# A change to a kernel

A Trainium2 kernel in Tile. Each change is traced through the code before it is run; then its result is given, and at the end why.

## The inputs

From the reference program:

~~~python
D_MODEL = 1024
BATCH = 1
SEQ = 1024
DEPTH = 1
DEC_BATCH = 1
DEC_SEQ = 32
PAST_LEN = 128
CHUNK = 64
N_PAST_CHUNKS = 8
ATT_HEADS = 8
ATT_HEAD_DIM = 64
ATT_WIDTH = ATT_HEADS * ATT_HEAD_DIM
MAX_REL = 256
REL_SIZE = MAX_REL + CHUNK
M_HEADS = 4
M_HEAD_DIM = 128
M_WIDTH = M_HEADS * M_HEAD_DIM
CONV_W = 4
D_FF = -(-8 * D_MODEL // (3 * 256)) * 256
IN_WIDTH = 3 * ATT_WIDTH + 4 * M_WIDTH + 2 * M_HEADS + 2 * D_MODEL
EPS = 1e-6
NEG = -1e30
kernel_name = 'hybrid_stream_bandattn_mlstm_step'
_drawn_inputs = setup_inputs
def setup_inputs(seed: int = 0) -> dict:
    key = jax.random.key(seed)
    ks = jax.random.split(key, 32)
    f32 = jnp.float32
    D = D_MODEL
    def nrm(k, shape, scale):
        return jax.random.normal(k, shape, f32) * scale
    pc = min(N_PAST_CHUNKS * CHUNK, PAST_LEN)
    b_if = jnp.concatenate([
        nrm(ks[14], (DEPTH, M_HEADS), 0.1),
        jnp.linspace(3.0, 6.0, M_HEADS, dtype=f32)[None, :] + nrm(ks[15], (DEPTH, M_HEADS), 0.1),
    ], axis=-1)
    return {
        'x_prompt': nrm(ks[0], (BATCH, SEQ, D), 1.0),
        'x_sample': nrm(ks[1], (DEC_BATCH, DEC_SEQ, D), 1.0),
        'cache_k': nrm(ks[2], (DEPTH, DEC_BATCH, pc, ATT_HEADS, ATT_HEAD_DIM), 1.0),
        'cache_v': nrm(ks[3], (DEPTH, DEC_BATCH, pc, ATT_HEADS, ATT_HEAD_DIM), 1.0),
        'state_conv': nrm(ks[4], (DEPTH, DEC_BATCH, CONV_W - 1, 2 * M_WIDTH), 1.0),
        'state_C': nrm(ks[5], (DEPTH, DEC_BATCH, M_HEADS, M_HEAD_DIM, M_HEAD_DIM), 1.0),
        'state_n': nrm(ks[6], (DEPTH, DEC_BATCH, M_HEADS, M_HEAD_DIM), 1.0),
        'state_m': nrm(ks[7], (DEPTH, DEC_BATCH, M_HEADS), 1.0),
        'c_prompt': nrm(ks[8], (BATCH, D), 1.0),
        'c_sample': nrm(ks[9], (DEC_BATCH, D), 1.0),
        'w_ada': nrm(ks[10], (DEPTH, D, 6 * D), 0.5 * D ** -0.5),
        'b_ada': nrm(ks[11], (DEPTH, 6 * D), 0.02),
        'g_mix': 1.0 + nrm(ks[12], (DEPTH, D), 0.02),
        'w_in': nrm(ks[13], (DEPTH, D, IN_WIDTH), D ** -0.5),
        'b_if': b_if,
        'conv_w': nrm(ks[16], (DEPTH, CONV_W, 2 * M_WIDTH), CONV_W ** -0.5),
        'conv_b': nrm(ks[17], (DEPTH, 2 * M_WIDTH), 0.02),
        'rel_bias': nrm(ks[18], (DEPTH, ATT_HEADS, REL_SIZE), 0.5),
        'mh_gain': 1.0 + nrm(ks[19], (DEPTH, M_WIDTH), 0.02),
        'w_br_att': nrm(ks[20], (DEPTH, ATT_WIDTH, D), ATT_WIDTH ** -0.5),
        'w_br_mlstm': nrm(ks[21], (DEPTH, M_WIDTH, D), M_WIDTH ** -0.5),
        'w_out': nrm(ks[22], (DEPTH, D, D), D ** -0.5),
        'g_ffn': 1.0 + nrm(ks[23], (DEPTH, D), 0.02),
        'w_gate_up': nrm(ks[24], (DEPTH, D, 2 * D_FF), D ** -0.5),
        'w_down': nrm(ks[25], (DEPTH, D_FF, D), D_FF ** -0.5),
        'g_final': 1.0 + nrm(ks[26], (D,), 0.02),
    }
def setup_inputs(seed=0):
    import zlib
    import numpy as np
    out = dict(_drawn_inputs(seed))
    spreads = {}
    factors = {'cache_k': 3.1, 'rel_bias': 4.908, 'mh_gain': 28.668, 'g_ffn': 8.0, 'g_final': 7.47}
    for name, (base, spread) in spreads.items():
        noise = np.random.default_rng([zlib.crc32(name.encode()), seed]).standard_normal(out[name].shape)
        drawn = base * np.exp(spread * noise) if base else spread * noise
        out[name] = jnp.asarray(drawn.astype(out[name].dtype))
    for name, factor in factors.items():
        out[name] = (out[name] * factor).astype(out[name].dtype)
    return out
~~~

## The kernel

This version passes the check below. Parts that the changes do not touch are left out, as marked.

~~~python
from contextlib import ExitStack
import concourse.bass as bass
import concourse.tile as tile
from concourse import mybir
from concourse.masks import make_identity
from concourse._compat import with_exitstack
F32 = mybir.dt.float32
F32R = mybir.dt.float32r
BF16 = mybir.dt.bfloat16
AF = mybir.ActivationFunctionType
ALU = mybir.AluOpType
ENG = mybir.EngineType
PSUM = bass.MemoryType.PSUM
DRAM = bass.MemoryType.DRAM
P = 128
D = 1024
S = 1024
TS = 32
T = S + TS
NT = 352
TILES = [(0, NT), (NT, 2 * NT), (2 * NT, 3 * NT)]
KD = D // P
H = 8
DH = 64
# ... lines 25 to 27 left out
EPS = 1e-6
# ... lines 29 to 31 left out
NB = 9
NC = NB * MH
QA, KA, VA, QM, KM, VM, OM, GT, GA, GM = 0, 512, 1024, 1536, 2048, 2560, 3072, 3584, 3592, 4616
R_ADA, R_GMIX, R_GFFN, R_GAIN, R_CW, R_CB, R_C = 0, 48, 56, 64, 68, 100, 108
PASSES = ((0, 0), (1, 0), (0, 1))
ROWS = ((slice(0, DH), slice(DH, P)), (slice(DH, P), slice(0, DH)))
def col_segments(lo, hi):
    out = []
    if lo < S:
        out.append((0, lo, min(hi, S)))
    if hi > S:
        out.append((1, max(lo, S), hi))
    return out
class Weights:
    def __init__(self):
        self.blocks = []
        self.loaded = self.split_n = self.done = 0
        self.ahead = 2
# ... lines 50 to 52 left out
    def advance(self):
        blocks = self.blocks
        n = len(blocks)
        while self.done < n and blocks[self.done][2] == 0:
            self.done += 1
        while True:
            room = self.split_n < min(n, self.done + self.ahead) and self.split_n < self.loaded - (self.loaded < n)
            if room and blocks[self.split_n] is self.hold:
                return
            if room and sum(x[4] for x in blocks[self.done:self.split_n + 1]) <= 4:
                x = blocks[self.split_n]
                x[3] = x[1](x[3])
                self.split_n += 1
            elif self.loaded < min(n, self.split_n + 3):
                x = blocks[self.loaded]
                x[3] = x[0]()
                self.loaded += 1
            else:
                return
    def load(self, n):
        while self.loaded < n:
            x = self.blocks[self.loaded]
            x[3] = x[0]()
            self.loaded += 1
    def use(self, w):
        self.advance()
        assert any(w is x for x in self.blocks[self.done:self.split_n])
# ... lines 80 to 82 left out
class Side:
# ... lines 84 to 97 left out
    def tick(self):
        for job in list(self.jobs):
            job[2] += job[1]
            while job[2] >= 1.0 and job in self.jobs:
                job[2] -= 1.0
                self.step(job)
    def drain(self, job):
        while job in self.jobs:
            self.step(job)
    def flush(self, n=1 << 30):
        while self.later and n:
            self.later.pop(0)()
            n -= 1
@with_exitstack
# ... lines 112 to 118 stand in the diff
    dbg=None,
):
# ... lines 121 to 128 stand in the diff
    wraw = ctx.enter_context(tc.tile_pool(name="wraw", bufs=3))
    wsp = ctx.enter_context(tc.tile_pool(name="wsp", bufs=4))
    tmp = ctx.enter_context(tc.tile_pool(name="tmp", bufs=4))
    dr = ctx.enter_context(tc.tile_pool(name="scratch", bufs=1, space=DRAM))
# ... lines 133 to 139 left out
    def nm(s):
        uid[0] += 1
        return f"{s}_{uid[0]}"
    def slot(shape, dt=F32):
        return slots.tile(shape, dt, tag="s", name=nm("s"))
    def tmpt(shape=(P, T), dt=F32):
        return tmp.tile(list(shape), dt, tag="t", name=nm("t"))
    def mmt():
        return mm.tile([P, 512], F32, tag="mm", name=nm("mm"))
    def ps_s():
        return ps.tile([P, 1024], F32, tag="S", name=nm("psS"))
    def ps_t():
        return ps.tile([P, 1024], F32, tag="PT", name=nm("psT"))
    def ps_v():
        return ps.tile([P, 512], F32, tag="pv", name=nm("psV"))
    def f(ap):
        return ap.bitcast(F32)
    side = Side()
    W = Weights()
    ident = cp.tile([P, P], F32, name="ident")
    make_identity(nc, ident)
    ones = cp.tile([P, 2], F32, name="ones")
# ... lines 162 to 183 stand in the diff
        at, i = base, 0
        while i < len(widths):
            pt = mmt()
            o, start = 0, at
            while i < len(widths) and o + widths[i] <= 512:
                n = widths[i]
                pe.transpose(pt[:, o:o + n], col[:n, i:i + 1].to_broadcast([n, P]), ident[:n, :n])
                o += n
# ... lines 192 to 324 stand in the diff
        act.activation(dst[:, 0], src, AF.Copy)
        eng.tensor_tensor(dst[:, 1], src, f(dst[:, 0]), op=ALU.subtract)
    def weight(parts, nk, uses=3, home=None):
        def load():
            raw = wraw.tile([P, KD, P], F32, tag="wraw", name=nm("wraw"))
            k = 0
            for src in parts:
                n = src.shape[0] // P
                sp.dma_start(raw[:, k:k + n], src.rearrange("(k p) c -> p k c", p=P))
                k += n
            return raw
        def split(raw):
            if home is slots:
                t = slot([P, 2, KD, P], F32R)
# ... lines 339 to 345 left out
        return [load, split, uses, None, 0 if home is slots else -(-nk // 4)]
    def unit(w, w0, xt, lo, hi, last=True):
        wt = W.use(w)
        pt = mmt()
        n = len(xt)
        for k in range(n):
            for q, (a, b) in enumerate(PASSES):
                pe.matmul(pt[:, :hi - lo], wt[(w0 + k) // 4][:, a, (w0 + k) % 4], xt[k][:, b, lo:hi],
                          start=(k == 0 and q == 0), stop=(k == n - 1 and q == 2))
            if k % 2 == 0 and k:
                side.flush(1)
            if k % 2 == 1:
                side.tick()
        if last:
# ... lines 360 to 428 stand in the diff
    ap_ = att_cm.__enter__()
    ya_d = dr.tile([4, P, T], F32, name="ya_d")
    rb_d = dr.tile([H, P, FLEN], F32, name="rb_d")
    g_d = dr.tile([16, P, T], F32, name="g_d")
    m_d = dr.tile([NC, P], F32, name="m_d")
    def w_cols(c0, home=None):
        return weight([w_in[:, c0:c0 + P]], KD, 3, home)
    plan = []
    att_q, att_k, att_v, vst_t, kf_t, vf_t = {}, {}, {}, {}, {}, {}
    def k_block(hp):
        w = w_cols(KA + hp * P)
        def run():
            kt = att_k[hp] = slot([P, 2, T], F32R)
            kf = ap_.tile([P, T - 512], F32, tag="kf", name=nm("kf"), bufs=1)
            for lo, hi, pt in units(w):
# ... lines 444 to 454 left out
        run.w = w
        return run
    def sample_tail(src, out, hp):
        pt = mmt()
# ... lines 459 to 467 left out
    def v_block(hp):
        w = w_cols(VA + hp * P)
        def run():
# ... lines 471 to 480 left out
        run.w = w
        return run
    def split_heads(dst, src, eng=None):
        hi, lo = (dst[:, :, :, 0], dst[:, :, :, 1]) if len(dst.shape) == 5 else (dst[:, :, 0], dst[:, :, 1])
# ... lines 485 to 488 left out
        dve.tensor_tensor(lo, src, f(hi), op=ALU.subtract)
# ... lines 490 to 492 left out
        pt = mmt()
# ... lines 494 to 499 left out
    def v_sample(hp, vf):
        vst = vst_t[hp] = ap_.tile([TS, 2, 2, DH], F32R, tag="vst", name=nm("vst"))
        stg = sample_tail(vf[:, S:T], new_v_s, hp)
        split_heads(vst, stg.rearrange("p (h d) -> p h d", h=2), dve)
    def low_queries(hp, lo, hi):
        for hh, (u, v) in enumerate(ROWS):
            dve.tensor_tensor(q_low[0][u, hh, lo:hi], q_raw[hp][u, lo:hi], f(att_q[hp][u, hh, lo:hi]), op=ALU.subtract)
    def q_block(hp):
        w = w_cols(QA + hp * P, None if hp else slots)
        def run():
            qt = att_q[hp] = slot([P, 2, T], F32R)
            raw = q_raw[hp] = tmpt()
            if hp == 0:
                ada_load(0)
                ql = slot([P, 2, T], F32R)
# ... lines 515 to 522 stand in the diff
                for hh, (u, v) in enumerate(ROWS):
                    pool.tensor_scalar(qt[v, hh, lo:hi], f(qt[u, hh, lo:hi]), 1.0, 1.0, op0=ALU.mult, op1=ALU.mult)
                if hp == 0:
                    low_queries(hp, lo, hi)
        run.w = w
        return run
    def gate_block(g, j):
        w = w_cols((GA, GM)[g] + j * P)
        def run():
            raw = tmpt()
            for lo, hi in TILES:
                pt = unit(w, 0, hs, lo, hi)
                act.activation(raw[:, lo:hi], pt, AF.Copy)
            sp.dma_start(g_d[2 * j + g], raw)
        run.w = w
        return run
    ckv_t = []
# ... lines 540 to 547 left out
    def cache_kv(ckv):
        t = slot([P, 2, 2, 512], F32R)
        cv = t[:, 0].rearrange("p s c -> p (s c)").rearrange("p (h s d) -> p h s d", s=2, d=DH)
        ck = t[:, 1].rearrange("p s (g t) -> p s g t", g=4)
        k4 = ckv[:, 0].rearrange("p (g t) -> p g t", g=4)
        for hh, (u, v) in enumerate(ROWS):
            act.activation(ck[u, hh], k4[u], AF.Copy)
        for hh, (u, v) in enumerate(ROWS):
            dve.tensor_tensor(ck[v, hh], k4[u], f(ck[u, hh]), op=ALU.subtract)
        split_heads(cv, ckv[:, 1].rearrange("p (h d) -> p h d", d=DH), dve)
        ckv_t.extend([ck, cv])
    def rel_bias_tile(h):
        bt = ap_.tile([P, WIN], F32, tag="bias", name=nm("bias"))
        base = rb_d[h]
        sp.dma_start(bt, bass.AP(base.tensor, base.offset + 127, [[FLEN - 1, P], [1, WIN]]))
        pool.memset(bt[0:64, 576:640], -BIG)
# ... lines 564 to 571 stand in the diff
        yield
        yaT = tmpt()
        bts = {}
        yps = {}
        def scores(it):
# ... lines 577 to 581 left out
            st = ap_.tile([P, WIN], F32, tag="st", name=nm("st"), bufs=3)
            mx = ap_.tile([P, 4], F32, tag="mx", name=nm("mx"), bufs=4)
            if qi < 8:
# ... lines 585 to 588 left out
                for o, a, b in parts:
                    for i, x in enumerate((qt, ql)):
                        pe.matmul(sc[:, o:o + b - a], x[:, hh, q0:q0 + P], kt[:, hh, k0 + a:k0 + b],
                                  start=(i == 0), stop=(i == 1))
                so, bi, sv = st[:, :w], bt[:, WIN - w:], sc[:, :w]
                if len(parts) == 2:
                    so = so.rearrange("p (a b) -> p a b", a=2)
# ... lines 596 to 602 stand in the diff
                so, bi, sv = st[:n, :w], bt[:n, 384:384 + w], sc[:n, :w]
            dve.tensor_tensor_reduce(so, sv, bi, -1.0, 3.0e38, ALU.add, ALU.min, mx[:n, 1:2])
            act.activation(st[:n, :w], st[:n, :w], AF.Exp, bias=mx[:n, 1:2], scale=-1.0, accum_out=mx[:n, 2:3])
# ... lines 606 to 609 left out
        def transposed(st, n, w):
            pT = ps_t()
            pv = ap_.tile([P, 2, WIN], F32R, tag="pT", name=nm("pT"))
            if n == P:
                for b in range(w // P):
                    pe.transpose(pT[:, b * P:(b + 1) * P], st[:, b * P:(b + 1) * P], ident)
                cuts = [(P, 0, w)]
            else:
                pe.transpose(pT[:, :TS], st[:TS, :P], ident[:TS, :TS])
                pe.transpose(pT[:TS, TS:2 * TS], st[:TS, P:w], ident[:TS, :TS])
                cuts = [(P, 0, TS), (TS, TS, 2 * TS)]
            for m, a, b in cuts:
                act.activation(pv[:m, 0, a:b], pT[:m, a:b], AF.Copy)
            return pT, pv, cuts
        def low_part(pT, pv, cuts):
            for m, a, b in cuts:
# ... lines 626 to 631 stand in the diff
            yp = yps[0]
            if qi < 8:
                i, c, a = 2, P, (qi - 1) * P
                kb0 = max(0, qi * P - 512) // P
                yo = yp[:, (qi % 2) * 256:(qi % 2 + 1) * 256]
                terms = [(vt[:, kb0 + b, hh], pv[:, :, b * P:(b + 1) * P]) for b in range(w // P)]
            else:
                i, c, a = 1, TS, S
                yo = yp[:, :2 * TS]
                terms = [(cv[:, 2 * hp + hh], pv[:, :, :TS]), (vst[:, hh], pv[:TS, :, TS:2 * TS])]
            for b, (v, p) in enumerate(terms):
# ... lines 643 to 695 left out
    def vm_block(pr):
        wd = 256 + (8 if pr == 0 else 0)
        def load():
            raw = slot([P, KD, 264])
            sp.dma_start(raw[:, :, :256],
                         w_in[:, VM + pr * 256:VM + (pr + 1) * 256].rearrange("(k p) c -> p k c", p=P))
            if pr == 0:
                sp.dma_start(raw[:, :, 256:264], w_in[:, GT:GT + 8].rearrange("(k p) c -> p k c", p=P))
            return raw
# ... lines 705 to 713 left out
        def run():
# ... lines 715 to 737 left out
        run.w = w
# ... lines 739 to 747 left out
        act.activation(z, z, AF.Exp, scale=-1.0)
# ... lines 749 to 771 left out
        pt = mmt()
# ... lines 773 to 783 left out
        pt = mmt()
# ... lines 785 to 795 left out
        pt = mmt()
# ... lines 797 to 815 left out
        pt = mmt()
# ... lines 817 to 822 left out
        act.activation(WI, M, AF.Exp, bias=mcol[:, 0:1], scale=-1.0)
        yield
        dve.tensor_tensor(EN, M, bT, op=ALU.add)
        act.activation(EN, EN, AF.Exp, scale=-1.0)
        act.activation(WS, cT, AF.Exp, bias=mcol[:, 1:2])
# ... lines 828 to 834 left out
        pt = mmt()
# ... lines 836 to 855 left out
        run.w = w
# ... lines 857 to 908 left out
            Wt = mp.tile([P, 2, P], F32, tag="W", name=nm("W"), bufs=3)
# ... lines 910 to 955 left out
            sq = mp.tile([P, P], F32, tag="sq", name=nm("sq"))
# ... lines 957 to 995 left out
        return gp.tile([P, 512], F32, tag="wa", name=nm("wa"), bufs=2)
# ... lines 997 to 1003 left out
        junk = gp.tile([P, 512], BF16, tag="junk", name="junk", bufs=1)
        sums = gp.tile([P, 2, 4, 2, KD], F32, tag="sums", name="sums", bufs=1)
        for half in range(2):
# ... lines 1007 to 1023 left out
        bias = cols[:, r0:r0 + 4 * KD].rearrange("p (v j) -> p v j", v=4)
# ... lines 1025 to 1039 left out
        run.w = w
        return run
    def branch_operands():
# ... lines 1043 to 1054 left out
        for b in range(4):
            raw = tmpt()
# ... lines 1057 to 1067 left out
    gates = [(g, j) for j in range(KD) for g in range(2)]
# ... lines 1069 to 1091 left out
    segs = [
# ... lines 1093 to 1103 left out
    for _, blocks, _, _ in segs:
        for run in blocks:
            W.add(run.w)
    class Seven:
        def __init__(self, src):
            self.s = {}
            raw = {}
            def load(c):
                raw[c] = wraw.tile([P, KD, P], F32, tag="wraw", name=nm("wraw"))
                sp.dma_start(raw[c], src(c).rearrange("(k p) c -> p k c", p=P))
# ... lines 1114 to 1144 left out
    class Fifteen:
# ... lines 1146 to 1169 left out
        def load(self, i):
            if i == 3:
                self.raw[i] = hk_pool[0].tile([P, 4, P], F32, tag="spare", name=nm("spare"))
                return
            if i == 2 and hk_pool:
                raw = hk_pool[0].tile([P, KD, P], F32, tag="raw", name=nm("raw"))
            else:
                raw = wraw.tile([P, KD, P], F32, tag="wraw", name=nm("wraw"))
            self.raw[i] = raw
            sp.dma_start(raw, self.rows[i].rearrange("(k p) c -> p k c", p=P))
# ... lines 1180 to 1200 left out
    def last_blocks(src):
        raw = []
        def load():
            raw.append(wraw.tile([P, KD, P], F32, tag="wraw", name=nm("wraw")))
            sp.dma_start(raw[0], src.rearrange("(k p) c -> p k c", p=P))
# ... lines 1206 to 1227 left out
    KP = NF - NSEVEN * KD
# ... lines 1229 to 1233 left out
    for w in w_merge + w_o[0] + w_o[1] + [w for ws in w_f for w in ws]:
        W.add(w)
    for x in fifteen:
        for w in x.blocks:
            W.add(w)
    for w in w_last[0] + w_last[1] + w_d0:
        W.add(w)
    prev = None
    for x in seven_d[0] + seven_d[1]:
        for i, w in enumerate(x.blocks[:6]):
            W.add(w)
            if i == 3 and prev:
                W.add(prev.blocks[6])
        prev = x
# ... lines 1248 to 1264 stand in the diff
        job = None
        if i == 1:
            ada = side.start(ada_rest(), ADA_STEPS, 495)
        if gen is not None:
            ticks = sum(4 * run.w[2] for run in blocks)
            delay = 13 if i >= 5 else 0
            job = side.start(gen(), steps, ticks - delay - 4, delay)
        for run in blocks:
            run()
# ... lines 1274 to 1280 left out
    def x2_tile(dt=F32):
        return x2p.tile([P, 2, T], dt, tag="x2", name=nm("x2"), bufs=4)
    xq = [x2_tile() for _ in range(4)]
    x2 = [xq[j % 4][:, j // 4] for j in range(KD)]
# ... lines 1285 to 1290 left out
    open_sl()
    merged = []
    for j in range(KD):
# ... lines 1294 to 1300 stand in the diff
            act.activation(ga[:, lo:hi], ga[:, lo:hi], AF.Sigmoid)
            pm = unit(w_merge[j], 4, ym, lo, hi, False)
            dve.tensor_tensor(gm[:, lo:hi], pm, gm[:, lo:hi], op=ALU.mult)
            pa = unit(w_merge[j], 0, ya, lo, hi)
# ... lines 1305 to 1308 left out
    ss, rb2 = tmpt(), tmpt()
    sq_last = {}
    h2 = []
    def third_tile():
        return sl_pool[0].tile([P, NT], F32, tag="sl", name=nm("sl"))
    def statistics(lo, hi):
        subs = [(a, min(a + P, hi)) for a in range(lo, hi, P)]
        pt = ps_v()
        rs = sl_pool[0].tile([P, 2, 4], F32, tag="rs", name=nm("rs"), bufs=2)
        dve.memset(rs[:, 0], 1.0)
        sq = sq_last[lo]
# ... lines 1320 to 1331 left out
        for i, (lo, hi) in enumerate(tiles):
# ... lines 1333 to 1370 left out
    def pipelined(items):
        last = []
        for sums, dst, src in items:
# ... lines 1374 to 1377 left out
        for _ in range(2):
            last.append((None, None))
            yield from parts_of(last)
    def parts_of(last):
        if last[-2:-1] and last[-2][0] is not None:
            dst, src = last[-2]
            act.activation(dst[:, 0], src, AF.Copy)
        if last[-3:-2] and last[-3][0] is not None:
            dst, src = last[-3]
# ... lines 1387 to 1389 left out
    late = {}
# ... lines 1391 to 1444 left out
        lo, hi = t
# ... lines 1446 to 1450 left out
        lo, hi = t
# ... lines 1452 to 1454 left out
    for pi, tiles in enumerate(parts):
        if pi == 1:
            job = side.start(second_norm(parts[0]), 15, 50)
        for j in range(KD):
            for lo, hi in tiles:
# ... lines 1460 to 1465 left out
                else:
                    sq = third_tile()
# ... lines 1468 to 1480 left out
    W.ahead = 4
# ... lines 1482 to 1489 left out
    for fb in range(2, NPLAIN):
        at = tmpt()
# ... lines 1492 to 1526 left out
        first = set()
# ... lines 1528 to 1574 left out
        for _ in range(2):
# ... lines 1576 to 1580 left out
        a0 = Act(fb, g0)
# ... lines 1582 to 1592 left out
    x2 = [xq[j % 4][:, j // 4] for j in range(KD)]
    cut = TILES[2][0]
    BEFORE = 12
    FIRST = BEFORE + 3 * KD
# ... lines 1597 to 1616 left out
        def subtract(dst, x, y, at=work_at):
# ... lines 1618 to 1644 left out
        at = FIRST + 28
# ... lines 1646 to 1669 left out
    def beside(units=2):
        through[0] += 1
        run_steps(units)
    at = tmpt()
    for c in range(2):
        a0, a1, d = w_last[c]
        outs = []
        acc = bank()
        times(a0, FORMS[8], acc, stop=False)
# ... lines 1679 to 1683 left out
        times(a0, FORMS[11], acc, stop=False)
# ... lines 1685 to 1692 left out
        last = third_tile()
        act.activation(last, x, AF.Copy)
        dve.tensor_tensor(last, last, y, op=ALU.subtract)
# ... lines 1696 to 1703 left out
    for _ in range(3):
# ... lines 1705 to 1720 left out
    def seven_down(x, g, c1, c2, prev):
        b, o = iter(x.blocks), operands[g]
        c11, c12, c21, c22 = (c[:, thirds[i]] for c in (c1, c2) for i in range(2))
        def product(name, acc=None):
            acc = times(next(b), o[name], bank() if acc is None else acc, onto=acc is not None)
            beside(1 + through[0] % 2)
            return acc
# ... lines 1728 to 1742 left out
    last = None
    for g in range(NSEVEN):
        for j in range(4):
            last = seven_down(seven_d[g][j], g, cs[j], cs[j + 4], last)
    last()
    class Finish:
# ... lines 1749 to 1765 left out
        def scale(self):
# ... lines 1767 to 1780 left out
    class End:
# ... lines 1782 to 1787 left out
        def take(self, j0, j1, part):
            for i, (a, b) in enumerate(self.cuts):
# ... lines 1790 to 1793 left out
                act.activation(self.ys[i][:n, j0 * P:j1 * P], py[:n, (j0 - 4 * h) * P:(j1 - 4 * h) * P], AF.Square,
                               scale=D ** -0.5, accum_out=self.st[:n, part, i:i + 1])
        def ahead(self):
# ... lines 1797 to 1803 left out
        def last(self):
# ... lines 1805 to 1817 left out
    def finish_some(ranges):
# ... lines 1819 to 1822 left out
        last = None
        for a, b in ranges:
# ... lines 1825 to 1829 left out
            last = x
# ... lines 1831 to 1835 left out
    for j in range(KD):
        if j == KD - 1:
            side.drain(job)
            end = End()
        acc = bank()
        for w, (k0, k1) in zip(w_d1[j], chunks):
            wt = W.use(w)
            for k in range(k0, k1):
                while steps and (min(k + 4, NF - 1), 2) not in piece_of:
                    steps.pop(0)[2]()
                for q, (u, v) in enumerate(PASSES):
# ... lines 1847 to 1850 left out
            W.used(w)
            if j == KD - 1 and k0 == 0:
                end.ahead()
        while steps:
            steps.pop(0)[2]()
        for c, a, b in col_segments(cut, T):
            dve.scalar_tensor_tensor(x2[j][:, a:b], acc[:, a - cut:b - cut], gt2[:, c, j:j + 1], x2[j][:, a:b],
                                     op0=ALU.mult, op1=ALU.add)
    end.last()
    close_sl()
# ... lines 1861 to 1867 stand in the diff
_OUTS = [(1, S, D), (1, TS, D), (4, P, 512), _V, (P, 3, KD), (1, 1, MH, P, P), (1, 1, MH, P), (1, 1, MH),
         (4, P, TS), (1, 1, TS, H, DH), (P, 3, KD), (1, 1, MH, P, P), (1, 1, MH, P), (1, 1, MH)]
def kernel(**inputs):
    import numpy as _np
# ... lines 1872 to 1877 left out
    for name in _INS:
        if name == "params":
            a = _np.concatenate([_np.asarray(inputs[n]).reshape(-1, P) for n in _PARAMS]).T
        elif name == "c_rows":
# ... lines 1882 to 1891 stand in the diff
            a = a.reshape(P, 4, P).transpose(2, 1, 0).reshape(P, 512)
        if name == "state_conv":
            a = a.reshape(24, P).T
        a = _np.ascontiguousarray(a)
        arrays[f"in_{name}_dram"] = a
        args.append(nc.dram_tensor(f"in_{name}_dram", a.shape, _mybir.dt.from_np(a.dtype), kind="ExternalInput").ap())
    for i, shape in enumerate(_OUTS):
        args.append(nc.dram_tensor(f"out_{i}_dram", shape, F32, kind="ExternalOutput").ap())
# ... lines 1900 to 1903 left out
    for i in (2, 8):
        outs[i] = _np.ascontiguousarray(outs[i].transpose(2, 0, 1)).reshape(1, 1, -1, H, DH)
# ... lines 1906 to 1908 left out
~~~

## The check

Each version is built for the chip and then run in the instruction-level simulator with its race detector on. The run must end, and the outputs must be finite and agree with the reference within bounds. A version can fail by a data race, a semaphore race, a deadlock, NaN or inf, wrong values, a read of memory that it has not written, or a refusal by the build. The simulator fills memory that was never written with NaN and refuses most reads of bytes that still belong to an earlier tile. Tile gives a tile its slot at its first write; tiles of one tag take their slots in the order in which the code first writes them, while other ready work may be reordered; a deadlock over slots is found when the kernel is built.

## Change 1, to the kernel above

~~~diff
--- before.py
+++ after.py
@@ -112,7 +112,7 @@
 def hybrid_stream_step(
     ctx: ExitStack,
     tc: tile.TileContext,
-    x_prompt, x_sample, cache_k, cache_v, state_conv, state_C, state_n, state_m,
+    x_t, cache_k, cache_v, state_conv, state_C, state_n, state_m,
     params, c_rows, w_ada, w_mod, w_in, b_if, rel_row, w_br_att, w_br_mlstm, w_out, w_gate_up, w_down, g_final,
     y_prompt, y_sample, new_k_p, new_v_p, new_conv_p, new_C_p, new_n_p, new_m_p,
     new_k_s, new_v_s, new_conv_s, new_C_s, new_n_s, new_m_s,
@@ -121,8 +121,7 @@
     nc = tc.nc
     dbg = dbg or {}
     pe, act, dve, pool, sp = nc.tensor, nc.scalar, nc.vector, nc.gpsimd, nc.sync
-    xp, xs_in = x_prompt[0], x_sample[0]
-    w_in, w_ada, w_out, w_down = w_in[0], w_ada[0], w_out[0], w_down[0]
+    w_in, w_out, w_down = w_in[0], w_out[0], w_down[0]
     w_bra, w_brm, w_gu = w_br_att[0], w_br_mlstm[0], w_gate_up[0]
     cp = ctx.enter_context(tc.tile_pool(name="const", bufs=1))
     slots = ctx.enter_context(tc.tile_pool(name="slots", bufs=16))
@@ -162,22 +161,12 @@
     pool.memset(ones, 1.0)
     mhalf = cp.tile([P, 16], F32, name="mhalf")
     pool.memset(mhalf, -0.5)
-    ssq = cp.tile([P, NB], F32, name="ssq")
-    pool.memset(ssq, 1.0)
+    roots = cp.tile([P, 2, NB], F32, name="roots")
+    pool.memset(roots, 1.0)
     NR = R_C + 16
     cols = cp.tile([P, NR], F32, name="cols")
-    xtok = []
-    for i in range(KD):
-        if i % 2 == 0:
-            xt = slot([P, 2, D])
-            xtok += [xt[:, 0], xt[:, 1]]
-        sp.dma_start(xtok[i], xp[i * P:(i + 1) * P])
-    pool.dma_start(cols, params)
-    xsm = tmpt((TS, D))
-    sp.dma_start(xsm, xs_in)
+    act.dma_start(cols, params)
     csil = cp.tile([P, KD, 2], F32, name="csil")
-    def param_cols():
-        act.activation(csil, cols[:, R_C:R_C + 16].rearrange("p (c k) -> p k c", c=2), AF.Silu)
     def bc2(ap):
         return ap.unsqueeze(1).to_broadcast([P, 2, KD])
     def bcast_cols(dst, col, widths, base):
@@ -192,133 +181,103 @@
                 i += 1
             act.activation(dst[:, start:start + o], pt[:, :o], AF.Copy)
             at += o
-    rstd = cp.tile([P, NB], F32, name="rstd")
     xres = dr.tile([KD, P, T], F32, name="xres")
-    xTs, xTp, xns = [], [], []
+    xTp = [slot([P, 2, T]) for _ in range(KD // 2)]
+    xTs = [xTp[j // 2][:, j % 2] for j in range(KD)]
+    CUT = TILES[2][0]
     for j in range(KD):
-        if j % 2 == 0:
-            xT2 = slot([P, 2, T])
-            xTp.append(xT2)
-        xTs.append(xT2[:, j % 2])
+        sp.dma_start(xTs[j][:, :CUT], x_t[j][:, :CUT])
+    first_cols = (KA, VA, QA)
+    first_ws = [wraw.tile([P, KD, P], F32, tag="wraw", name=nm("wraw")) for _ in first_cols]
     was = []
-    first_ws, first_cols = [], (KA, VA)
-    def load_ada(n):
-        while len(was) < n:
-            wa = slot([P, 2048])
-            sp.dma_start(wa, w_ada[len(was) * P:(len(was) + 1) * P, 0:2048])
-            was.append(wa)
-    load_ada(KD)
-    def square_sum(i):
-        n = P if i < 8 else TS
-        src = xtok[i] if i < 8 else xsm
-        junk = tmpt((P, D), BF16)
-        dve.tensor_tensor_reduce(junk[:n], src, src, 1.0, 0.0, ALU.mult, ALU.add, ssq[:n, i:i + 1])
-    def x_transposes(g, j):
-        pt = mmt()
-        for n in range(2):
-            for i in range(2):
-                at = (2 * n + i) * P
-                pe.transpose(pt[:, at:at + P], xtok[2 * g + i][:, (j + n) * P:(j + n + 1) * P], ident)
-        act.activation(xTp[j // 2][:, :, g * 256:(g + 1) * 256], pt.rearrange("p (n t) -> p n t", n=2), AF.Copy)
-    for g in range(4):
+    def load_ada():
+        j = len(was)
+        wa = slot([P, 2, D])
         for i in range(2):
-            square_sum(2 * g + i)
-        for j in range(0, KD, 2):
-            x_transposes(g, j)
-        if g == 2:
-            param_cols()
-    square_sum(8)
-    for j0 in range(0, KD, 4):
-        pt = mmt()
-        for j in range(j0, j0 + 4):
-            pe.transpose(pt[:, (j - j0) * TS:(j - j0 + 1) * TS], xsm[:, j * P:(j + 1) * P], ident[:TS, :TS])
-        for j in range(j0, j0 + 4):
-            act.activation(xTs[j][:, S:T], pt[:, (j - j0) * TS:(j - j0 + 1) * TS], AF.Copy)
-    pool.tensor_scalar(ssq, ssq, 1.0 / D, EPS, op0=ALU.mult, op1=ALU.add)
-    pool.tensor_tensor(rstd, ssq, mhalf[:, :NB], op=ALU.pow)
+            sp.dma_start(wa[:, i], w_ada[i, j])
+        was.append(wa)
+    def load_first(half):
+        for raw, c in zip(first_ws, first_cols):
+            sp.dma_start(raw[:, 4 * half:4 * half + 4], w_in[512 * half:512 * half + 512, c:c + P].rearrange(
+                "(k p) c -> p k c", p=P))
+    crow = slot([P, 2, D])
+    load_ada()
+    load_first(0)
+    load_ada()
+    for i, xp in enumerate(xTp):
+        sp.dma_start(xp[:, :, CUT:], x_t[2 * i:2 * i + 2].rearrange("n p t -> p n t")[:, :, CUT:])
+    load_ada()
+    load_first(1)
+    for _ in range(3, KD):
+        load_ada()
     RB = tmpt()
-    psH, psA = ps_v(), ps_t()
-    acv = [tmpt((P, D)) for _ in range(2)]
-    sum_at = [psH, psA[:, 512:]]
-    def shift_part(k, c, a, b):
-        o, w, x = acv[c][:, a * P:b * P], was[k][:, a * P:b * P], csil[:, k, c:c + 1]
-        if k == 0:
-            dve.tensor_scalar(o, w, x, None, op0=ALU.mult)
-        else:
-            dve.scalar_tensor_tensor(o, w, x, o, op0=ALU.mult, op1=ALU.add)
-    def first_ada():
-        first_load()
-        for k in range(KD):
-            for b in range(KD):
-                out = psA[:, b * P:(b + 1) * P]
-                c = csil[:, k].unsqueeze(1).to_broadcast([P, DH, 2])
-                pe.matmul(out.rearrange("p (r c) -> p r c", c=2), was[k][:, D + b * P:D + (b + 1) * P], c,
-                          start=(k == 0 and b % 4 == 0), stop=(k == KD - 1), skip_group_check=True)
-            if k < KD - 1:
-                for c in range(2):
-                    shift_part(k, c, 0, KD)
-            else:
-                shift_part(k, 0, 0, 2)
-                shift_part(k, 1, 0, 2)
-                shift_part(k, 0, 2, KD)
-            if k == 0:
-                bcast_cols(RB, rstd, [P] * 8 + [TS], 0)
-    def first_load():
-        for _ in range(2):
-            first_ws.append(wraw.tile([P, KD, P], F32, tag="wraw", name=nm("wraw")))
-        for half in range(2):
-            for raw, c in zip(first_ws, first_cols):
-                sp.dma_start(raw[:, 4 * half:4 * half + 4], w_in[512 * half:512 * half + 512, c:c + P].rearrange(
-                    "(k p) c -> p k c", p=P))
-        W.loaded = 2
-        W.load(3)
-    def row_sums(c, a, b):
-        for b in range(a, b):
-            at = (b % 4) * P + c * DH
-            pe.matmul(sum_at[b // 4][:, at:at + DH], acv[c][:, b * P:(b + 1) * P],
-                      ones[:, 0:1].to_broadcast([P, DH]), start=(c == 0 and b % 4 == 0), stop=True,
-                      skip_group_check=True)
-            if c == 1 and b >= 2:
-                pe.matmul(sum_at[b // 4][:, at:at + DH], was[KD - 1][:, b * P:(b + 1) * P],
-                          csil[:, KD - 1, 1:2].to_broadcast([P, DH]), start=False, stop=True, skip_group_check=True)
+    junk = tmpt((P, D), BF16)
+    gb1 = cp.tile([P, KD], F32, name="gb1")
+    sha = cp.tile([P, 2, KD], F32, name="sha")
     sh1 = cp.tile([P, 2, KD], F32, name="sh1")
     s1 = cp.tile([P, 2, KD], F32, name="s1")
-    def first_shift(a, b):
-        p3 = sum_at[a // 4].rearrange("p (b c r) -> p c b r", c=2, r=DH)[:, :, a % 4:a % 4 + b - a, 0]
-        dve.tensor_tensor(sh1[:, :, a:b], p3, cols[:, R_ADA + a:R_ADA + b].unsqueeze(1).to_broadcast([P, 2, b - a]),
-                          op=ALU.add)
-    def first_scale():
-        p3 = psA.rearrange("p (b r) -> p r b", r=P)[:, 0:2]
-        dve.tensor_tensor(s1, p3, bc2(cols[:, R_ADA + 8:R_ADA + 16]), op=ALU.add)
-        dve.scalar_tensor_tensor(s1, s1, 1.0, bc2(cols[:, R_GMIX:R_GMIX + 8]), op0=ALU.add, op1=ALU.mult)
+    gm1 = cols[:, R_GMIX:R_GMIX + KD]
+    psA, psH = ps_t(), ps_v()
+    tok = psA[:, 512:]
+    def conditioning():
+        act.activation(csil, cols[:, R_C:R_C + 16].rearrange("p (c k) -> p k c", c=2), AF.Silu)
+        for c in range(2):
+            for h in range(2):
+                pt = mmt()
+                for i in range(4):
+                    k = R_C + 8 * c + 4 * h + i
+                    pe.transpose(pt[:, i * P:(i + 1) * P], cols[:, k:k + 1].to_broadcast([P, P]), ident)
+                act.activation(crow[:, c, h * 512:(h + 1) * 512], pt, AF.Silu)
+        dve.scalar_tensor_tensor(gb1, cols[:, R_ADA + 8:R_ADA + 16], 1.0, gm1, op0=ALU.add, op1=ALU.mult)
+    sq = {}
+    def square(j, lo, hi):
+        sq[j] = tmpt()
+        act.activation(sq[j][:, :hi - lo], xTs[j][:, lo:hi], AF.Square)
+    def add_squares(i, j, n):
+        dve.tensor_tensor(sq[i][:, :n], sq[i][:, :n], sq[j][:, :n], op=ALU.add)
+    def subs(lo, hi):
+        return [(a, min(a + P, hi)) for a in range(lo, hi, P)]
+    def token_sums(j, tiles, begin, end):
+        col = 0
+        for lo, hi in tiles:
+            for a, b in subs(lo, hi):
+                a0 = tiles[0][0]
+                pe.matmul(tok[:b - a, col:col + 1], sq[j][:, a - a0:b - a0], ones[:, 0:1],
+                          start=(begin and col == 0), stop=end, skip_group_check=True)
+                col += 1
+    def token_roots(t, col):
+        n = TILES[t][1] - TILES[t][0] - 2 * P
+        r = roots[:, :, 3 * t:3 * t + 3]
+        dve.tensor_scalar(r[:, 0, :2], tok[:, col:col + 2], 1.0 / D, EPS, op0=ALU.mult, op1=ALU.add)
+        dve.tensor_scalar(r[:n, 0, 2:], tok[:n, col + 2:col + 3], 1.0 / D, EPS, op0=ALU.mult, op1=ALU.add)
+        pool.tensor_tensor(r[:, 1], r[:, 0], mhalf[:, :3], op=ALU.pow)
+    def scale_sums(j, i=0):
+        at = 2 * (KD * i + j)
+        for k in range(KD):
+            pe.matmul(psH[:, at:at + 2], was[j][:, i, k * P:(k + 1) * P], csil[:, k], start=(k == 0), stop=(k == KD - 1),
+                      skip_group_check=True)
+    def scale_done(j):
+        act.activation(s1[:, :, j], psH[:, 2 * j:2 * j + 2], AF.Identity, scale=gm1[:, j:j + 1], bias=gb1[:, j:j + 1])
+    def shift_sums(j, c):
+        dve.tensor_tensor_reduce(junk, was[j][:, 1], crow[:, c], 1.0, 0.0, ALU.mult, ALU.add, sha[:, c, j:j + 1])
+    def shift_done(j, c):
+        act.activation(sh1[:, c, j:j + 1], sha[:, c, j:j + 1], AF.Identity, bias=cols[:, R_ADA + j:R_ADA + j + 1])
     hs = []
-    def scaled_x(j, lo=0, hi=T):
-        if j % 2 == 0 and lo == 0:
-            xn2 = slot([P, 2, T])
-            xns.extend([xn2[:, 0], xn2[:, 1]])
-        for c, a, b in col_segments(lo, hi):
-            dve.scalar_tensor_tensor(xns[j][:, a:b], xTs[j][:, a:b], s1[:, c, j:j + 1], RB[:, a:b], op0=ALU.mult,
-                                     op1=ALU.mult)
-    def high_h(j, lo=0, hi=T):
+    def scaled_x(j, lo, hi):
+        x = xTs[j][:, lo:hi]
+        dve.tensor_tensor(x, x, RB[:, lo:hi], op=ALU.mult)
+    def high_h(j, lo, hi):
         if lo == 0:
             hs.append(slot([P, 2, T], F32R))
         for c, a, b in col_segments(lo, hi):
-            x = xns[j][:, a:b]
-            if c == 1:
-                act.activation(x, x, AF.Identity, bias=sh1[:, c, j:j + 1])
-            act.activation(hs[j][:, 0, a:b], x, AF.Identity, bias=sh1[:, c, j:j + 1] if c == 0 else 0.0)
-    def low_h(j, lo=0, hi=T):
+            act.activation(hs[j][:, 0, a:b], xTs[j][:, a:b], AF.Identity, scale=s1[:, c, j:j + 1],
+                           bias=sh1[:, c, j:j + 1])
+    def whole_h(j, lo, hi):
         for c, a, b in col_segments(lo, hi):
-            x, o, h = xns[j][:, a:b], hs[j][:, 1, a:b], f(hs[j][:, 0, a:b])
-            if c == 0:
-                dve.scalar_tensor_tensor(o, x, sh1[:, c, j:j + 1], h, op0=ALU.add, op1=ALU.subtract)
-            else:
-                pool.tensor_tensor(o, x, h, op=ALU.subtract)
-    def first_h(j):
-        for lo, hi in TILES if j == 1 else [(0, T)]:
-            high_h(j, lo, hi)
-        scaled_x(j + 1) if j + 1 < KD else None
-        low_h(j)
+            x = xTs[j][:, a:b]
+            act.activation(x, x, AF.Identity, scale=s1[:, c, j:j + 1], bias=sh1[:, c, j:j + 1])
+    def low_h(j, lo, hi):
+        dve.tensor_tensor(hs[j][:, 1, lo:hi], xTs[j][:, lo:hi], f(hs[j][:, 0, lo:hi]), op=ALU.subtract)
     def wsplit_tile():
         return wsp.tile([P, 2, 4, P], F32R, tag="wsp", name=nm("wsp"))
     def split_to(dst, src, eng=dve):
@@ -360,69 +319,118 @@
             W.used(w)
         return pt[:, :hi - lo]
     first = {}
-    def first_split(half):
-        for w in W.blocks[:2]:
-            if half == 0:
+    def first_high(i, half):
+        w, raw = W.blocks[i], first_ws[i]
+        if half == 0:
+            if i < 2:
                 w[3] = [wsplit_tile(), wsplit_tile()]
-        for w, raw in zip(W.blocks, first_ws):
-            act.activation(w[3][half][:, 0], raw[:, 4 * half:4 * half + 4], AF.Copy)
+            else:
+                t = slot([P, 2, KD, P], F32R)
+                w[3] = [t[:, :, :4], t[:, :, 4:]]
+        act.activation(w[3][half][:, 0], raw[:, 4 * half:4 * half + 4], AF.Copy)
     def first_low(i, half):
         hi, lo = (W.blocks[i][3][half][:, x] for x in (0, 1))
         dve.tensor_tensor(lo, first_ws[i][:, 4 * half:4 * half + 4], f(hi), op=ALU.subtract)
-    def first_units(ws):
+    def first_units():
+        early, late = TILES[:2], TILES[2]
+        conditioning()
+        for j in range(KD):
+            square(j, 0, CUT)
+            if j % 2:
+                add_squares(j - 1, j, CUT)
+                token_sums(j - 1, early, j == 1, j == KD - 1)
+        scale_sums(0)
+        scale_sums(0, 1)
+        first_high(0, 0)
+        for t, (lo, hi) in enumerate(early):
+            token_roots(t, 3 * t)
+            bcast_cols(RB, roots[:, 1, 3 * t:3 * t + 3], [b - a for a, b in subs(lo, hi)], lo)
+        scale_done(0)
+        for c in range(2):
+            at = 2 * KD + c
+            act.activation(sh1[:, c, 0:1], psH[:, at:at + 1], AF.Identity, bias=cols[:, R_ADA:R_ADA + 1])
         S = ps_s()
-        pts = [[mmt() for _ in TILES], [S[:, :512], S[:, 512:], psA[:, :512]]]
-        wts = [w[3] for w in ws]
+        pts = [[S[:, :512], S[:, 512:]], [psA[:, :512], mmt()], [mmt(), mmt()], ]
+        last = [tok, psH]
         def product(k, i, q, t):
             (a, b), (lo, hi) = PASSES[q], TILES[t]
-            pe.matmul(pts[i][t][:, :hi - lo], wts[i][k // 4][:, a, k % 4], hs[k][:, b, lo:hi],
+            out = last[i] if t == 2 else pts[i][t]
+            pe.matmul(out[:, :hi - lo], W.blocks[i][3][k // 4][:, a, k % 4], hs[k][:, b, lo:hi],
                       start=(k == 0 and q == 0), stop=(k == KD - 1 and q == 2))
-        for t, (lo, hi) in enumerate(TILES):
+        for t, (lo, hi) in enumerate(early):
             scaled_x(0, lo, hi)
-            if t == 0:
-                first_shift(0, 2)
             high_h(0, lo, hi)
-            for i in range(2):
-                product(0, i, 0, t)
-            row_sums(0, t + 5, t + 6)
-        for i in range(2):
+            first_high(t + 1, 0)
+        whole_h(0, 0, CUT)
+        for i in range(3):
             first_low(i, 0)
-            for t in range(3):
-                product(0, i, 1, t)
-        row_sums(1, 4, KD)
-        for lo, hi in TILES:
-            low_h(0, lo, hi)
-        for lo, hi in TILES:
-            scaled_x(1, lo, hi)
-        for i in range(2):
-            for t in range(3):
-                product(0, i, 2, t)
-        for k in range(1, KD):
-            first_h(k)
-            if k == 1:
-                first_shift(2, 4)
-                first_shift(4, KD)
-                W.split_n = 2
-                W.ahead = 3
+        def late_squares(j0, j1):
+            for j in range(j0, j1):
+                square(j, *late)
+                if j > j0:
+                    add_squares(j0, j, NT)
+            token_sums(j0, [late], j0 == 0, j1 == KD)
+        def late_h(j):
+            scaled_x(j, *late)
+            high_h(j, *late)
+            whole_h(j, *late)
+            low_h(j, *late)
+        for k in range(KD):
+            n = k + 1
+            for i in range(3):
+                for t in range(2):
+                    product(k, i, 0, t)
+            if n < KD:
+                scale_sums(n)
+                shift_sums(n, 0)
+                scaled_x(n, 0, CUT)
+                scale_done(n)
+                shift_done(n, 0)
+                high_h(n, 0, CUT)
+                whole_h(n, 0, CUT)
+            low_h(k, 0, CUT)
+            for i in range(3):
+                for t in range(2):
+                    product(k, i, 1, t)
             if k in (1, 2):
-                if k == 1:
-                    first_split(1)
+                late_squares(4 * k - 4, 4 * k)
+            if k == 3:
+                token_roots(2, 0)
+                at = 0
+                for i, (a, b) in enumerate(subs(*late)):
+                    pe.transpose(tok[:, 64 + at:64 + at + b - a], roots[:b - a, 1, 6 + i:7 + i].to_broadcast([b - a, P]),
+                                 ident[:b - a, :b - a])
+                    at += b - a
+                act.activation(RB[:, late[0]:late[1]], tok[:, 64:64 + at], AF.Copy)
+            if 1 <= k <= 3:
+                first_high(k - 1, 1)
                 first_low(k - 1, 1)
-            if k == 6:
-                W.advance()
-            order = [(i, q, t) for i in range(2) for q in range(3) for t in range(3)]
-            if k == KD - 1:
-                order.sort(key=lambda x: (x[0], x[2]))
-            for x in order:
-                product(k, *x)
-        for w, pt in zip(ws, pts):
-            first[id(w)] = [p[:, :hi - lo] for p, (lo, hi) in zip(pt, TILES)]
-            for _ in TILES:
+            if n < KD:
+                shift_sums(n, 1)
+                shift_done(n, 1)
+            if k >= 4:
+                late_h(k - 4)
+            for i in range(3):
+                for t in range(2):
+                    product(k, i, 2, t)
+            if k == 5:
+                W.loaded = W.split_n = 3
+                W.load(6)
+        for j in range(4, KD):
+            late_h(j)
+        for k in range(KD):
+            for q in range(3):
+                for i in range(2):
+                    product(k, i, q, 2)
+        for i, w in enumerate(W.blocks[:3]):
+            first[id(w)] = [p[:, :NT] for p in (pts[i] + last[i:i + 1])]
+            for _ in first[id(w)]:
                 W.used(w)
+        W.advance()
     def units(w):
         done = first.get(id(w))
         for t, (lo, hi) in enumerate(TILES):
-            yield lo, hi, done[t] if done else unit(w, 0, hs, lo, hi)
+            yield lo, hi, done[t] if done and t < len(done) else unit(w, 0, hs, lo, hi)
     gp_cm = tc.tile_pool(name="gates", bufs=1)
     gp = gp_cm.__enter__()
     att_cm = tc.tile_pool(name="att", bufs=2)
@@ -515,8 +523,7 @@
                 for hh, (u, v) in enumerate(ROWS):
                     pool.memset(f(ql[v, hh]), 0.0)
                 q_low.append(ql)
-            for lo, hi in TILES:
-                pt = unit(w, 0, hs, lo, hi)
+            for lo, hi, pt in units(w):
                 act.activation(raw[:, lo:hi], pt, AF.Copy, scale=DH ** -0.5)
                 for hh, (u, v) in enumerate(ROWS):
                     act.activation(qt[u, hh, lo:hi], pt[u], AF.Copy, scale=DH ** -0.5)
@@ -564,8 +571,7 @@
         pool.memset(bt[64:128, 0:64], -BIG)
         return bt
     def attention(hp):
-        ck, cv = ckv_t
-        kt, qt, vt, vst = att_k[hp], att_q[hp], att_v[hp], vst_t[hp]
+        kt, qt = att_k[hp], att_q[hp]
         ql = q_low[0]
         if hp:
             low_queries(hp, 0, T)
@@ -596,7 +602,7 @@
                     bi = bi.rearrange("p (a b) -> p a b", a=2)
                     sv = sc.rearrange("p (a b) -> p a b", a=2)[:, :, :w // 2]
             else:
-                n, w = TS, P + TS
+                n, w, ck = TS, P + TS, ckv_t[0]
                 for o, b, keys in ((0, P, ck[:, hh, hp]), (P, w, kt[:, hh, S:T])):
                     for i, x in enumerate((qt, ql)):
                         pe.matmul(sc[:TS, o:b], x[:, hh, S:T], keys, start=(i == 0), stop=(i == 1))
@@ -626,6 +632,7 @@
                 dve.tensor_tensor(pv[:m, 1, a:b], pT[:m, a:b], f(pv[:m, 0, a:b]), op=ALU.subtract)
         def values(it, pv, w):
             hh, qi = it
+            vt, vst, cv = att_v[hp], vst_t[hp], ckv_t[1]
             hd = slice(hh * DH, (hh + 1) * DH)
             if qi % 2 == 0:
                 yps[0] = ps_v()
@@ -1248,17 +1255,7 @@
     W.add(prev.blocks[6])
     for w in [w for ws in w_d1 for w in ws]:
         W.add(w)
-    first_ada()
-    first_split(0)
-    row_sums(0, 0, 2)
-    row_sums(1, 0, 2)
-    row_sums(0, 2, 4)
-    row_sums(1, 2, 4)
-    first_scale()
-    row_sums(0, 4, 5)
-    for j in range(KD):
-        sp.dma_start(xres[j], xTs[j])
-    first_units([run.w for run in segs[0][1][:2]])
+    first_units()
     W.ahead = 2
     for i, (before, blocks, gen, steps) in enumerate(segs):
         before()
@@ -1294,7 +1291,7 @@
         ga, gm = tmpt(), tmpt()
         sp.dma_start(ga, g_d[2 * j])
         sp.dma_start(gm, g_d[2 * j + 1])
-        sp.dma_start(x2[j], xres[j])
+        sp.dma_start(x2[j], x_t[j])
         mg = slot([P, 2, T], F32R)
         for lo, hi in TILES:
             act.activation(gm[:, lo:hi], gm[:, lo:hi], AF.Sigmoid)
@@ -1861,7 +1858,7 @@
     pb_cm.__exit__(None, None, None)
     mm_cm.__exit__(None, None, None)
 _PARAMS = ["b_ada", "g_mix", "g_ffn", "mh_gain", "conv_w", "conv_b", "c_prompt", "c_sample"]
-_INS = ["x_prompt", "x_sample", "cache_k", "cache_v", "state_conv", "state_C", "state_n", "state_m",
+_INS = ["x", "cache_k", "cache_v", "state_conv", "state_C", "state_n", "state_m",
         "params", "c_rows", "w_ada", "w_mod", "w_in", "b_if", "rel_bias",
         "w_br_att", "w_br_mlstm", "w_out", "w_gate_up", "w_down", "g_final"]
 _V = (1, 1, 512, H, DH)
@@ -1882,10 +1879,17 @@
             a = _np.concatenate([_np.asarray(inputs["c_prompt"]), _np.asarray(inputs["c_sample"])])
         elif name == "w_mod":
             a = _np.asarray(inputs["w_ada"])[0, :, 2 * D:].reshape(2, 512, 4 * KD, P).transpose(0, 2, 3, 1)
+        elif name == "x":
+            a = _np.concatenate([_np.asarray(inputs[n])[0] for n in ("x_prompt", "x_sample")])
+            a = a.T.reshape(KD, P, T)
+        elif name == "w_ada":
+            a = _np.asarray(inputs["w_ada"])[0, :, :2 * D].reshape(KD, P, 2, KD, P)
+            shift = a[:, :, 0].transpose(2, 3, 0, 1).copy()
+            scale = a[:, :, 1].transpose(2, 1, 0, 3)
+            shift[0] = a[:, :, 0, 0].transpose(1, 0, 2)
+            a = _np.stack([scale, shift]).reshape(2, KD, P, D)
         else:
             a = _np.asarray(inputs[name])
-        if name == "w_ada":
-            a = a[:, :, :2 * D]
         if name == "rel_bias":
             a = _np.pad(a[0][:, ::-1], ((0, 0), (383, 64)), mode="edge")
         if name == "cache_k":
~~~

### Trace

1. Hunks in order.
 - Signature: `x_t` replaces two inputs; `w_ada` loses `[0]`.
 - Setup: `roots` replaces `ssq`/`rstd`; `cols` loads on the ACT queue. `xTp` (tag `s`) is loaded by DMA, and `was` becomes eight `[P, 2, D]` slots. A `crow` slot and a third `first_ws` are added.
 - Norm and conditioning: squares, `tok = psA[:, 512:]`, `psH`, `sha`, `gb1`, in-place `xTs`.
 - `first_units`: three blocks, early tiles 0 and 1, then late tile 2.
 - `q_block` uses `units(w)`; `attention` reads its tables later; `xres` is no longer written before `first_units`, and the load of `x2[j]` no longer reads it.
 - Host: `x` and a repacked `w_ada`.

2. Host layout. `x` is (1056, 1024) transposed and reshaped to (8, 128, 1056), so `x_t[j][p, t]` is feature 128j+p. `w_ada` reshapes to (k, p, 2, j, m). `scale` becomes (j, p, k, m): a slice `was[j][:, 0, k*P:(k+1)*P]` is [p, m], the stationary operand for `csil[:, k]`. `shift` becomes (j, m, k, p): partition m, free index 128k+p, which suits a row reduction. `shift[0]` is put back to (p, k, m), and only j=0 takes the matmul `scale_sums(0, 1)`. `.copy()` makes it writable. The old code took its scale from `D + b * P`, so half 1 is scale, as in `a[:, :, 1]`. This agrees.

3. Conditioning values. The transpose of column `R_C + 8c + 4h + i`, broadcast, gives out[f, p] = c[p], written into `crow[:, c, h*512...]` at 512h+128i. That order equals 128k+p. `gb1 = (b+1)*g`, and `scale_done` gives g*sum + (b+1)*g, which is g(1+scale). `sha` is written for j=1..7 by `shift_sums(n, c)` with n=1..7. `sh1[:, c, 0]` comes from `psH` column 16+c. Does any reader use `sha[:, :, 0]`? `shift_done` runs only for n≥1, so no unwritten byte is read.

4. Does the start of `scale_sums(0, 1)` destroy columns 0 and 1 before `scale_done(0)`? The Trainium skill (PSUM page) says that a starting matmul clears bits over the bank, not data. The sums for j=0 are complete and remain readable. Each later group runs k=0..7 without another `psH` group between.

5. Token sums. `subs(0, 352)` gives 128, 128, 96 and `subs(352, 704)` the same, so columns 0..5. The first call (j=1) starts at column 0 on all four quadrants; columns 1..5 find clear bits and overwrite. The calls for j=3, 5, 7 find them set and add. The late calls start at k=1 in column 0 and add at k=2. Does anything else start in that bank between those calls? Products for t=0,1 use `S`, `psA[:, :512]` and the mm tiles, and `scale_sums` uses `psH`. Nothing touches `tok`, so the late sum covers all eight j.

6. Roots. The third column writes only 96 rows, and the memset to 1.0 covers the rest for the pow. Pool reads and writes SBUF only; DVE reads PSUM. Early broadcasts fill RB 0..351 and 352..703. At k=3 the transposes write `tok` columns 64..415, inside 512, and ACT fills RB 704..1055. `late_h(0)` reads it at k=4.

7. In-place x. Is x squared after being scaled? Early squares all precede `scaled_x(0...)`. Late squares at k=1,2 precede `late_h` at k=4. `high_h` reads scaled x before `whole_h` overwrites it, and `low_h` subtracts afterwards. These are tracked accesses of ordinary tiles. `late_h` splits at 704..1024 and 1024..1056, with `sh1[:, 1, j]` ready from `shift_done(n, 1)`.

8. Slots, 16. In order of first write: four `xTp`, eight `was`, `crow` (13), `hs[0]` (14), the weight slot from `first_high(2, 0)` (15), `hs[1]` (16). `hs[2]` at k=1 needs one free: the last use of `was[0]` is `scale_sums(0, 1)`, before the loop. `hs[3]` at k=2 can take `was[1]`, last read by `shift_sums(1, 1)` at k=0. At k=6 `hs[7]` follows the same pattern; `was[5]` and `was[6]` are done. No cycle.

9. tmp, 4. Early squares pair up and retire at `token_sums` before RB is written. After that RB and `junk` hold two, while late squares need `sq[j0]` plus one `sq[j]`, retired by `add_squares`. That is exactly four.

10. Weights. Half 0 of three blocks is high before k=0 and low from `first_low(i, 0)`. At k=1,2,3 half 1 of blocks 0,1,2 is made, and k=4 is its first reader. wsp holds two blocks of two tiles, 4. `W.load(6)` at k=5 comes after `first_low(2, 1)` at k=3, so the three wraw slots can turn over. At the end, blocks 0 and 1 are charged three uses and block 2 two (`last[2:3]` is empty). With done=2 and split_n=3 `advance` splits block 3, now that the wsp tiles of block 0 are finished. For block 2 `units` falls to `unit` at t=2, its third use; block 2 lies in `blocks[done:split_n]`. The list of segments is left out, but `first_cols` and the slots home of `q_block(0)` agree with `KA, VA, QA`.

11. PSUM banks. S 2, psA 2, psH 1 and mm 3 make 8, the count the old six accumulators and sum tiles also fill. Conditioning and broadcasts use mm before the three lasting `mmt()` tiles are written. Inside the loop no `mmt()` is called. Final t=2 products start in `tok` and `psH` after RB is copied and the last `scale_done(7)` at k=6.

12. Can mm deadlock afterwards? Its three tiles hold V tile 1 and Q tiles 0, 1. `sample_tail`, which `v_sample` calls on `vf`, asks for an mm tile only after V is read in code order. The V read is ready work, needing no new mm tile, so it may go ahead and release one. V's staging lines are left out; the printed `kf` tag with `bufs=1` belongs to K, and nothing printed makes V wait on it. Q reads its two finished tiles before its `unit` asks for another. This closes on the printed lines.

13. Attention. `ck` is bound in the branch that uses it, and `vt, vst, cv` at the top of `values`. Any other use in left-out lines cannot be checked. The residual load `x_t[j]` has the same [P, T] values that `xres` had.

14. New constants are a few hundred bytes at most and the pool total cannot be formed. New operands are legal: fp32 matmuls with 1 and 2 columns, per-partition scale and bias in SBUF, accumulator outputs in fp32.

15. No printed line gives a failure. The riskiest new access is the long hold of all three mm tiles across `first_units` into the K block, closed by V's ready reads of `done[t]`. Next is the in-place `xTs`, closed by the order `high_h`, `whole_h`, `low_h`. The forecast is a pass, with the left-out staging lines as the main doubt.

Verdict before the run: it passes the check (chance of passing: 75 in 100).

### Result

The version passed the check.

## Why change 1 passed

A near version deadlocked:

~~~text
DeadlockException: Deadlock detected!
Tile wraw_59_570 (needed by I-571, InstDMACopy from kernel.py::292) is waiting for a slot of tag 'wraw' of pool 'wraw' (bufs=3); all of that tag's slots are held by wraw_5_107, wraw_6_108, wraw_7_109.
Tile t_50_372 (needed by I-373, InstActivation from kernel.py::235) is waiting for a slot of tag 't' of pool 'tmp' (bufs=4); all of that tag's slots are held by t_17_145, t_18_146, t_47_365, t_49_370.
Tile wa_148_1216 (needed by I-1217, InstDMACopy from kernel.py::1010) is waiting for a slot of tag 'wa' of pool 'gates' (bufs=2); all of that tag's slots are held by wa_122_1067, wa_72_751.
[cut]
~~~

From that version to this one:

~~~diff
--- before.py
+++ after.py
@@ -366,9 +366,8 @@
             first_low(i, 0)
         def late_squares(j0, j1):
-            for j in range(j0, j1, 2):
-                for i in range(2):
-                    square(j + i, *late)
-                add_squares(j, j + 1, NT)
-            add_squares(j0, j0 + 2, NT)
+            for j in range(j0, j1):
+                square(j, *late)
+                if j > j0:
+                    add_squares(j0, j, NT)
             token_sums(j0, [late], j0 == 0, j1 == KD)
         def late_h(j):
~~~

The `tmp` pool has four slots under tag `t`. Once the loop over `k` runs, `RB` and `junk` hold two of them: `late_h` and the later `shift_sums` calls still need them. The late squares therefore have two slots.

In `late_squares` this version calls `square(j, *late)` and then `add_squares(j0, j, NT)` before the next square. Only `sq[j0]` and one addend are live, 2 + 2 = 4, and each addend's slot returns after its add.

The near version squared pairs and kept each pair's sum. With `j0 = 0`, `sq[0]` waits for the last `add_squares(j0, j0 + 2, NT)` while `sq[2]` and `sq[3]` are written, so three squares are live, 2 + 3 = 5. The message shows this: `t_50_372`, needed by activation I-373, waits while `t_17_145`, `t_18_146`, `t_47_365` and `t_49_370` hold all four slots. By creation order these are likely `RB`, `junk`, `sq[0]` and `sq[2]`, with `t_50_372` as `sq[3]`. `sq[2]` can be released only after an add that needs `sq[3]`. The `wraw` and `wa` waits are likely downstream: `first_low` for the held raw tiles comes later in code. The rule comes from the message and the statement of slots at first write; the arithmetic comes from the code.

The trace in hindsight. The forecast was right. Step 9 decided it: `RB` and `junk` plus `sq[j0]` and one addend are "exactly four", the count the near version exceeds.
Step 7 has false words. Step 7 says "`sh1[:, 1, j]` ready from `shift_done(n, 1)`"; that covers j=1..7 only, and j=0 comes from the activation reading `psH[:, at:at + 1]`, as step 3 says.
Step 15 ranked the three held `mmt()` tiles riskiest, while step 9's zero-slack pool was the place that broke nearby.
Steps 10, 11, 12 and 13 leaned on left-out lines: the segment list, the PSUM pool sizes, V's staging and other attention reads. The pass settles those doubts for the build and simulator. A run on the chip is not run.

To carry over. When temporaries are reduced in a pool that also holds long-lived tiles, count the live tiles at each first write, partial sums included. Check that, when a tag is full, at least one held tile's releasing instruction neither needs a further tile from the same full tag nor stands, by its data or by a fixed engine order, behind an instruction that does.
